# A change to a kernel

A Trainium2 kernel in Tile. Each change is traced through the code before it is run; then its result is given, and at the end why.

## The inputs

From the reference program:

~~~python
D_MODEL = 1024
BATCH = 1
SEQ = 1024
DEPTH = 1
D_ATTN = D_MODEL // 2
HEAD_DIM_A = 64
N_HEADS_A = D_ATTN // HEAD_DIM_A
DILATED_PAIRS = ((128, 1), (512, 4), (2048, 16))
D_REC = D_MODEL - D_ATTN
HGRN_EXPAND = 128
N_HEADS_R = D_REC // HGRN_EXPAND
HEAD_DIM_R = D_REC // N_HEADS_R
HGRN_CHUNK = 32
D_FORGET = N_HEADS_R * HGRN_EXPAND
D_IN = 3 * D_ATTN + 2 * D_FORGET + 2 * D_REC
N_EXPERTS = 32
TOP_K = 4
D_FF = D_MODEL
SWIGLU_LIMIT = 7.0
SWIGLU_ALPHA = 1.702
MOE_BLOCK = 128
EPS = 1e-6
kernel_name = "hymba_style_dilated_attn_hgrn2_moe_block"
_drawn_inputs = setup_inputs
def setup_inputs(seed: int = 0) -> dict:
    key = jax.random.key(seed)
    ks = jax.random.split(key, 20)
    def nrm(k, shape, scale):
        return jax.random.normal(k, shape, jnp.float32) * scale
    return {
        "x": nrm(ks[0], (BATCH, SEQ, D_MODEL), 1.0),
        "c": nrm(ks[1], (BATCH, D_MODEL), 1.0),
        "w_ada": nrm(ks[2], (DEPTH, D_MODEL, 6 * D_MODEL), 0.5 * D_MODEL ** -0.5),
        "b_ada": nrm(ks[3], (DEPTH, 6 * D_MODEL), 0.02),
        "g_pre_mix": 1.0 + nrm(ks[4], (DEPTH, D_MODEL), 0.05),
        "g_post_mix": 1.0 + nrm(ks[5], (DEPTH, D_MODEL), 0.05),
        "w_in": nrm(ks[6], (DEPTH, D_MODEL, D_IN), D_MODEL ** -0.5),
        "attn_norm_w": 1.0 + nrm(ks[7], (DEPTH, D_ATTN), 0.05),
        "hgrn_lb": nrm(ks[8], (DEPTH + 1, D_FORGET), 0.5),
        "hgrn_norm_w": 1.0 + nrm(ks[9], (DEPTH, D_REC), 0.05),
        "w_out": nrm(ks[10], (DEPTH, D_MODEL, D_MODEL), D_MODEL ** -0.5),
        "g_pre_ffn": 1.0 + nrm(ks[11], (DEPTH, D_MODEL), 0.05),
        "g_post_ffn": 1.0 + nrm(ks[12], (DEPTH, D_MODEL), 0.05),
        "w_router": nrm(ks[13], (DEPTH, D_MODEL, N_EXPERTS), D_MODEL ** -0.5),
        "b_router": nrm(ks[14], (DEPTH, N_EXPERTS), 0.01),
        "w_gu": nrm(ks[15], (DEPTH, N_EXPERTS, D_MODEL, 2 * D_FF), D_MODEL ** -0.5),
        "b_gu": nrm(ks[16], (DEPTH, N_EXPERTS, 2 * D_FF), 0.02),
        "w_down": nrm(ks[17], (DEPTH, N_EXPERTS, D_FF, D_MODEL), D_FF ** -0.5),
        "b_down": nrm(ks[18], (DEPTH, N_EXPERTS, D_MODEL), 0.02),
    }
def setup_inputs(seed=0):
    import zlib
    import numpy as np
    out = dict(_drawn_inputs(seed))
    spreads = {}
    factors = {'hgrn_lb': 2.836,
     'hgrn_norm_w': 2.939,
     'g_post_ffn': 4.264,
     'b_router': 2.699,
     'b_gu': 8.0,
     'b_down': 8.0}
    for name, (base, spread) in spreads.items():
        noise = np.random.default_rng([zlib.crc32(name.encode()), seed]).standard_normal(out[name].shape)
        drawn = base * np.exp(spread * noise) if base else spread * noise
        out[name] = __import__('jax').numpy.asarray(drawn.astype(out[name].dtype))
    for name, factor in factors.items():
        out[name] = (out[name] * factor).astype(out[name].dtype)
    return out
~~~

## The kernel

This version passes the check below. Parts that the changes do not touch are left out, as marked.

~~~python
from contextlib import ExitStack
from itertools import chain
import numpy as np
import concourse.bass as bass
import concourse.tile as tile
from concourse import mybir
from concourse.bass import ds
from concourse._compat import with_exitstack
F32 = mybir.dt.float32
F32R = mybir.dt.float32r
BF = mybir.dt.bfloat16
I32 = mybir.dt.int32
U32 = mybir.dt.uint32
AF = mybir.ActivationFunctionType
OP = mybir.AluOpType
AX = mybir.AxisListType
PSUM = bass.MemoryType.PSUM
DRAM = bass.MemoryType.DRAM
T, D, E, K, FF = 1024, 1024, 32, 4, 1024
NT, KT = T // 128, D // 128
HK = KT // 2
TRASH = 128
TROW = T + 128
CAPS = [352, 288, 256, 240, 224, 208, 200, 192, 180, 176, 164, 160, 152, 148, 144, 136] + [128] * 14 + [64] * 2
ROWS = 192
ORDER = [1, 30, 0, 31] + [k for i in range(2, 16) for k in (i, 14 + i)]
SYNC = mybir.DependencyInfo(mybir.DependencyClass.Sync, mybir.DependencyReason.DATA)
NOSYNC = mybir.DependencyInfo(mybir.DependencyClass.NoSync, mybir.DependencyReason.DATA)
class Ctx:
    pass
def consts(g, tc, cst, cm, wk):
    nc = tc.nc
    d = wk.tile([128, 128], F32, name="cdiff", tag="hf")
    nc.gpsimd.iota(d, pattern=[[1, 128]], base=0, channel_multiplier=-1,
                   allow_small_or_imprecise_dtypes=True)
    g.ident = cst.tile([128, 128], F32, name="ident")
    nc.vector.tensor_scalar(g.ident, d, 0.0, None, op0=OP.is_equal)
    g.fold = cm.tile([128, 32], F32, name="fold")
    nc.vector.tensor_add(g.fold, g.ident[:, 0:32], g.ident[:, 32:64])
    nc.vector.tensor_add(g.fold, g.fold, g.ident[:, 64:96])
    nc.vector.tensor_add(g.fold, g.fold, g.ident[:, 96:128])
    g.fold64 = cst.tile([128, 64], F32, name="fold64")
    nc.vector.tensor_add(g.fold64, g.ident[:, :64], g.ident[:, 64:])
    g.rows4 = cm.tile([4, 128], F32, name="rows4")
    nc.gpsimd.iota(g.rows4, pattern=[[1, 128]], base=0, channel_multiplier=-32,
                   allow_small_or_imprecise_dtypes=True)
    nc.vector.tensor_scalar(g.rows4, g.rows4, 0.0, None, op0=OP.is_equal)
    g.before = cm.tile([128, 128], BF, name="before")
    nc.vector.tensor_scalar(g.before, d, 0.0, None, op0=OP.is_gt)
    g.ones = cm.tile([128, 128], BF, name="ones")
    nc.vector.memset(g.ones, 1.0)
    g.iota32 = cst.tile([128, 32], F32, name="iota32")
    nc.gpsimd.iota(g.iota32, pattern=[[1, 32]], base=0, channel_multiplier=0,
                   allow_small_or_imprecise_dtypes=True)
    g.eoff = cm.tile([128, 32], F32, name="eoff")
    nc.gpsimd.iota(g.eoff, pattern=[[TROW, 32]], base=0, channel_multiplier=0,
                   allow_small_or_imprecise_dtypes=True)
    g.rev32 = cm.tile([128, 32], F32, name="rev32")
    nc.gpsimd.iota(g.rev32, pattern=[[-1, 32]], base=31, channel_multiplier=0,
                   allow_small_or_imprecise_dtypes=True)
    g.tok = cm.tile([128, NT], I32, name="tok")
    nc.gpsimd.iota(g.tok, pattern=[[128, NT]], base=0, channel_multiplier=1)
    g.ecol = cst.tile([64, 128], F32, name="ecol")
    g.ecol2 = cst.tile([64, 1], F32, name="ecol2")
    nc.gpsimd.iota(g.ecol2, pattern=[[0, 1]], base=0, channel_multiplier=1, allow_small_or_imprecise_dtypes=True)
    g.caps = cst.tile([64, E], F32, name="caps")
    k = 0
    while k < E:
        n = k
        while n < E and CAPS[n] == CAPS[k]:
            n += 1
        nc.gpsimd.memset(g.caps[:, k:n], float(CAPS[k]))
        k = n
    g.st8 = cst.tile([64, 8], F32, name="st8")
    nc.gpsimd.iota(g.st8, pattern=[[128, 8]], base=0, channel_multiplier=0, allow_small_or_imprecise_dtypes=True)
    for s in range(2):
        nc.gpsimd.iota(g.ecol[32 * s:32 * s + 32], pattern=[[0, 128]], base=0, channel_multiplier=1,
                       allow_small_or_imprecise_dtypes=True)
def moe_setup(g, tc, cst, wk, dram):
# ... lines 80 to 94 left out
    g.wr = cst.tile([128, KT, E], F32, name="wr")
# ... lines 96 to 104 left out
def moe_biases(g, tc, wp, wk):
    nc = tc.nc
    bg = wp.tile([64, 2 * FF], F32, name="bgraw", tag="raw")
# ... lines 108 to 111 left out
    nc.scalar.activation(g.bg, bg, AF.Copy)
    nc.vector.tensor_sub(g.bg[32:64], bg[32:64], g.bg[32:64].bitcast(F32))
def down_biases(g, tc, wk):
    nc = tc.nc
    raw = wk.tile([96, D], F32, name="bdraw", tag="pwl")
    for s in range(3):
        nc.scalar.dma_start(raw[32 * s:32 * s + 32], g.b_down[0])
    g.bd = wk.tile([96, D], F32R, name="bd", tag="wada")
    nc.vector.tensor_copy(g.bd, raw)
    nc.vector.tensor_sub(g.bd[64:96], raw[64:96], g.bd[64:96].bitcast(F32))
def router(g, tc, hT, sm, ps):
    nc = tc.nc
    p4 = ps.tile([128, 512], F32, name="pl4", tag="o")
    for kt in range(KT):
# ... lines 126 to 129 left out
    nc.scalar.activation(a4, p4[:, :128], AF.Copy)
# ... lines 131 to 133 left out
def router_consts(g, tc, cst, wk, sm, ps):
# ... lines 135 to 139 left out
    w = wk.tile([128, KT, 128], F32, name="shfw", tag="vt")
    nc.vector.tensor_copy(w, pt[:, :8, None].to_broadcast([128, KT, 128]))
# ... lines 142 to 184 left out
    for k in range(K):
        st = nc.gpsimd.indirect_dma_start(
            out=g.table[:, :], out_offset=bass.IndirectOffsetOnAxis(ap=di[:, k:k + 1], axis=0),
            in_=tk[:, k, :], in_offset=None)
        for o in g.scats:
            tc.declare_no_dep(st.ins, o, reason="each pair has its own row")
        g.scats.append(st.ins)
    nc.vector.tensor_copy(g.Msb, g.Msum)
    return oh, gate
def y_init(g, tc, t, oh, gate, sm, wk, ps):
    nc = tc.nc
    t2 = sm.tile([128, K, E], F32, name="tmp2")
    nc.vector.tensor_mul(t2, oh, gate[:, :, None].to_broadcast([128, K, E]))
    G = sm.tile([128, E], F32, name="G")
    nc.vector.tensor_reduce(G, t2.rearrange("p k e -> p e k"), AX.X, OP.add)
    g3 = sm.tile([128, 3, E], F32R, name="g3")
    nc.vector.tensor_copy(g3[:, 0], G)
    nc.vector.tensor_sub(g3[:, 1], G, g3[:, 0].bitcast(F32))
    nc.vector.tensor_copy(g3[:, 2], G)
    pt = ps.tile([128, 512], F32, name="pgt", tag="pa")
    nc.tensor.transpose(pt[:96, :128], g3.rearrange("p a e -> p (a e)").bitcast(F32), g.ident)
    gt = sm.tile([96, 128], F32R, name="gt")
    nc.vector.tensor_copy(gt, pt[:96, :128])
    yi = wk.tile([128, D], F32, name="yi", tag="vt")
    for hf in range(2):
        py = ps.tile([128, 512], F32, name="py", tag="pa")
        nc.tensor.matmul(py, gt, g.bd[:, hf * 512:(hf + 1) * 512], start=True, stop=True)
        nc.scalar.activation(yi[:, hf * 512:(hf + 1) * 512], py, AF.Copy)
    nc.scalar.dma_start(g.yacc[t * 128:(t + 1) * 128, :], yi)
def sort_experts(g, tc, cst, sm, ps):
    nc = tc.nc
    pc = ps.tile([128, 512], F32, name="pc", tag="o")
    nc.tensor.matmul(pc[:, :E], g.ones, g.Msb, start=True, stop=True)
    key = sm.tile([128, E], F32, name="key")
    nc.vector.scalar_tensor_tensor(key, pc[:, :E], 32.0, g.rev32, op0=OP.mult, op1=OP.add)
    g.ids = cst.tile([128, E], F32, name="ids")
    g.idi = cst.tile([128, E], U32, name="idi")
    g.srt = cst.tile([128, E], F32, name="srt")
    for r in range(4):
        s = slice(8 * r, 8 * r + 8)
        nc.vector.max(g.srt[:, s], key)
        nc.vector.max_index(g.idi[:, s], g.srt[:, s], key)
        if r < 3:
            k2 = sm.tile([128, E], F32, name=f"key{r}")
            nc.vector.match_replace(k2, g.srt[:, s], key, -1.0)
            key = k2
    nc.vector.tensor_copy(g.ids, g.idi)
def split(g, tc, raw, wp):
# ... lines 233 to 240 stand in the diff
        nc.tensor.matmul(out, xh[:, k0 + i, :], wh[:, i, :], start=start and i == 0, stop=False)
        nc.tensor.matmul(out, xl[:, k0 + i, :], wh[:, i, :], start=False, stop=False)
    for i in range(HK):
        nc.tensor.matmul(out, xh[:, k0 + i, :], wl[:, i, :], start=False, stop=stop and i == HK - 1)
def transpose_split(g, tc, src, th, tl, k0, n, ps):
    nc = tc.nc
    pt = ps.tile([128, 512], F32, name="pts", tag="tp")
    for a in range(n):
        nc.tensor.transpose(pt[:, a * 128:(a + 1) * 128], src[:, a * 128:(a + 1) * 128], g.ident)
    hv = th[:, k0:k0 + n, :].rearrange("p a b -> p (a b)")
    nc.scalar.activation(hv, pt[:, :n * 128], AF.Copy)
    nc.vector.tensor_sub(tl[:, k0:k0 + n, :].rearrange("p a b -> p (a b)"), pt[:, :n * 128], hv.bitcast(F32))
def load_gu(g, nc, raw, e, c, s):
    v = g.w_gu[0, ds(e, 1)].rearrange("o (k p) f -> (o p) k f", p=128)[:, s * HK:(s + 1) * HK]
    return [nc.sync.dma_start(raw[:, :, a * 256:(a + 1) * 256], v[:, :, a * FF + c * 256:a * FF + (c + 1) * 256])
            for a in range(2)]
def load_dn(g, nc, raw, e, c, s):
    v = g.w_down[0, ds(e, 1)].rearrange("o (k p) f -> (o p) k f", p=128)[:, s * HK:(s + 1) * HK]
    return [nc.sync.dma_start(raw, v[:, :, c * 512:(c + 1) * 512])]
def swiglu(nc, wk, p):
    n = p.shape[1] // 2
    gm = wk.tile([128, n], F32, name="gm", tag="gm")
    nc.vector.tensor_scalar_min(gm, p[:, :n], 7.0)
    lc = wk.tile([128, n], F32, name="lc", tag="lc")
    nc.vector.tensor_scalar(lc, p[:, n:], 7.0, -7.0, op0=OP.min, op1=OP.max)
    sg = wk.tile([128, n], F32, name="sg", tag="sga")
    nc.scalar.activation(sg, gm, AF.Sigmoid, scale=1.702)
    nc.vector.tensor_mul(gm, gm, sg)
    act = wk.tile([128, n], F32, name="act", tag="act")
    nc.vector.scalar_tensor_tensor(act, lc, 1.0, gm, op0=OP.add, op1=OP.mult)
    return act
class Expert:
    def __init__(self, g, tc, k, pools):
        self.g, self.tc, self.k, self.n = g, tc, k, CAPS[k]
        self.wp, self.wk, self.sm, self.ps = pools
        self.blocks = [(o, min(128, self.n - o)) for o in range(0, self.n, 128)]
    def piece(self, load, c, s):
        raw = self.wp.tile([128, HK, 512], F32, name="raw", tag="raw")
        loads = load(self.g, self.tc.nc, raw, self.es, c, s)
        if self.g.pieces < 2:
            first = (self.g.scats[-1], self.g.gathered)[self.g.pieces]
            for x in loads:
                self.tc.add_manual_dep(x.ins, first.name, SYNC, reason="the first rows come first")
        self.g.pieces += 1
        return split(self.g, self.tc, raw, self.wp)
    def down_rows(self, c, side, m):
        nc = self.tc.nc
        nb = len(self.blocks)
        if c == 0:
            self.y = [self.wk.tile([128, D], F32, name="y", tag="row") for _ in range(nb)]
        p = []
        for j in range(nb):
            if j % 2 == 0:
                pp = self.ps.tile([128, 2, 512], F32, name="pd", tag="mm")
            p.append(pp[:, j % 2])
        for s in range(2):
            wh, wl = self.piece(load_dn, c, s)
            for j, (o, r) in enumerate(self.blocks):
                for a, w in ((0, wh), (1, wh), (0, wl)):
                    for i in range(HK):
                        nc.tensor.matmul(p[j][:r], m(j, a, s * HK + i), w[:, i, :], start=s + a + i == 0 and w is wh,
                                         stop=s == 1 and w is wl and i == HK - 1)
            side()
        for j, (o, r) in enumerate(self.blocks):
            nc.scalar.activation(self.y[j][:r, c * 512:(c + 1) * 512], p[j][:r], AF.Copy,
                                 scale=self.tab[:r, j, 1:2].bitcast(F32))
        if c == 1:
            scatter_rows(self, self.y)
class Few(Expert):
    def prep(self):
        nc, g = self.tc.nc, self.g
        get_table(self)
        xg, = gather_rows(self)
        self.xh = self.wk.tile([128, KT, 128], F32R, name="xh", tag="xh")
        self.xl = self.wk.tile([128, KT, 128], F32R, name="xl", tag="xl")
        self.sel = self.sm.tile([64, 128], F32R, name="sel", bufs=2)
        nc.vector.tensor_scalar(self.sel, g.ecol, g.ids[:64, self.k:self.k + 1], None, op0=OP.is_equal)
        self.ah = self.wk.tile([128, KT, 128], F32R, name="ah", tag="ah")
        self.al = self.wk.tile([128, KT, 128], F32R, name="al", tag="al")
        for hf in range(2):
            yield
            transpose_split(g, self.tc, xg[:, hf * 512:(hf + 1) * 512], self.xh, self.xl, 4 * hf, 4, self.ps)
    def gu(self, c, side):
        nc, g = self.tc.nc, self.g
        p = self.ps.tile([128, 2, 512], F32, name="pg", tag="mm")[:, 0]
        for s in range(2):
            wh, wl = self.piece(load_gu, c, s)
            gemm3(nc, p, self.xh, self.xl, s * HK, wh, wl, s == 0, False)
            if s == 1:
                nc.tensor.matmul(p, self.sel, g.bg.rearrange("p (s f) -> p s f", s=2)[:, :, c * 256:(c + 1) * 256],
                                 start=False, stop=True)
            side()
        act = swiglu(nc, self.wk, p)
# ... lines 334 to 339 left out
class Half(Few):
    def prep(self):
# ... lines 342 to 344 left out
        self.x = self.wk.tile([128, KT, 2, 64], F32R, name="xs", tag="xh")
        self.sel = self.sm.tile([64, 128], F32R, name="sel", bufs=2)
        nc.vector.tensor_scalar(self.sel, g.ecol, g.ids[:64, self.k:self.k + 1], None, op0=OP.is_equal)
        self.a = self.wk.tile([128, KT, 2, 64], F32R, name="as", tag="ah")
        yield
        pt = self.ps.tile([128, 512], F32, name="pxs", tag="tp")
        for kt in range(KT):
            nc.tensor.transpose(pt[:, kt * 64:(kt + 1) * 64], xg[:64, kt * 128:(kt + 1) * 128], g.ident[:64, :64])
        self.parts(self.x, pt.rearrange("p (k n) -> p k n", k=KT))
    def parts(self, dst, src):
        nc = self.tc.nc
        nc.scalar.activation(dst[:, :, 0], src, AF.Copy)
        nc.vector.tensor_sub(dst[:, :, 1], src, dst[:, :, 0].bitcast(F32))
    def gemm(self, p, m, k0, wh, wl, start, stop):
        nc = self.tc.nc
        for i in range(HK):
            nc.tensor.matmul(p, m[:, k0 + i].rearrange("p a b -> p (a b)"), wh[:, i, :], start=start and i == 0,
                             stop=False, skip_group_check=True)
        for i in range(HK):
            nc.tensor.matmul(p[:64], m[:, k0 + i, 0], wl[:, i, :], start=False, stop=stop and i == HK - 1,
                             skip_group_check=True)
    def gu(self, c, side):
        nc, g = self.tc.nc, self.g
        p = self.ps.tile([128, 2, 512], F32, name="pgs", tag="mm")[:, 0]
        for s in range(2):
            wh, wl = self.piece(load_gu, c, s)
            self.gemm(p, self.x, s * HK, wh, wl, s == 0, False)
# ... lines 372 to 377 left out
        nc.scalar.activation(ev, p, AF.Copy)
# ... lines 379 to 387 left out
    def down(self, c, side):
# ... lines 389 to 392 left out
        for s in range(2):
            wh, wl = self.piece(load_dn, c, s)
            self.gemm(p, self.a, s * HK, wh, wl, s == 0, s == 1)
            side()
        nc.scalar.activation(self.y[0][:, c * 512:(c + 1) * 512], p, AF.Copy, scale=self.tab[:, 0, 1:2].bitcast(F32))
        if c == 1:
            for o in (0, 64):
                scatter(self, self.tab[:64, 0, 0:1], self.y[0][o:o + 64])
class Many(Expert):
    def prep(self):
        nc, g, n = self.tc.nc, self.g, self.n
        self.two = 2 * n <= 512
        get_table(self)
        self.x = self.wk.tile([128, KT, 2, n], F32R, name="xb", tag="xb")
        self.a = self.wk.tile([128, KT, 2, n], F32R, name="ab", tag="ab")
        rows = gather_rows(self)
        br = self.sm.tile([16, 128], F32, name="br", bufs=1)
        nc.gpsimd.dma_start(br, g.b_gu[0, ds(self.eg, 1)].rearrange("o (a f) -> (o a) f", f=128))
        for hf in range(2):
            for (o, r), xg in zip(self.blocks, rows):
                yield
                pt = self.ps.tile([128, 512], F32, name="pxb", tag="tp")
                for a in range(4):
                    k0 = (4 * hf + a) * 128
                    nc.tensor.transpose(pt[:, a * r:(a + 1) * r], xg[:r, k0:k0 + 128], g.ident[:r, :r])
                pv = pt[:, :4 * r].rearrange("p (a b) -> p a b", b=r)
                hv = self.x[:, 4 * hf:4 * hf + 4, 0, o:o + r]
                nc.scalar.activation(hv, pv, AF.Copy)
                nc.vector.tensor_sub(self.x[:, 4 * hf:4 * hf + 4, 1, o:o + r], pv, hv.bitcast(F32))
        yield
        pt = self.ps.tile([128, 512], F32, name="pbb", tag="tp")
        nc.tensor.transpose(pt[:, :16], br, g.ident[:16, :16])
        self.bias = self.sm.tile([128, 16], F32, name="bcol", bufs=2)
        nc.vector.tensor_copy(self.bias, pt[:, :16])
    def gemm(self, p, m, wh, wl, s, cols):
        nc, n = self.tc.nc, self.n
        hi, lo = [], []
        for i in range(HK):
            k = s * HK + i
            if self.two:
                hi.append((p[:, :2 * n], wh[:, i, cols], m[:, k].rearrange("p a b -> p (a b)")))
            else:
                hi.append((p[:, :n], wh[:, i, cols], m[:, k, 0]))
                hi.append((p[:, :n], wh[:, i, cols], m[:, k, 1]))
            lo.append((p[:, :n], wl[:, i, cols], m[:, k, 0]))
        seq = hi + lo if s == 0 else lo + hi
        for j, (o, w, x) in enumerate(seq):
            nc.tensor.matmul(o, w, x, start=s == 0 and j == 0, stop=s == 1 and j == len(seq) - 1,
                             skip_group_check=True)
    def gu(self, c, side):
        nc, g, n = self.tc.nc, self.g, self.n
        p = [self.ps.tile([128, 2, 512], F32, name="pgb", tag="mm") for _ in range(2)]
        for s in range(2):
            wh, wl = self.piece(load_gu, c, s)
            for t in range(2):
                for h in range(2):
                    c0 = h * 256 + t * 128
                    self.gemm(p[t][:, h], self.x, wh, wl, s, slice(c0, c0 + 128))
            side()
        gl = self.wk.tile([128, 2, 2, n], F32, name="gl", tag="gl")
        for t in range(2):
            for h in range(2):
                j = 8 * h + 2 * c + t
                src = p[t][:, h, n:2 * n] if self.two else p[t][:, h, :n]
                nc.scalar.activation(gl[:, t, h], src, AF.Identity, bias=self.bias[:, j:j + 1])
            if self.two:
                nc.vector.tensor_add(gl[:, t], gl[:, t], p[t][:, :, :n])
        sg = self.wk.tile([128, 2, n], F32, name="sgb", tag="sg")
        ft = slice(2 * c, 2 * c + 2)
        nc.vector.tensor_scalar_min(gl[:, :, 0], gl[:, :, 0], 7.0)
        nc.scalar.activation(sg, gl[:, :, 0], AF.Sigmoid, scale=1.702)
        nc.vector.tensor_scalar(gl[:, :, 1], gl[:, :, 1], 7.0, -7.0, op0=OP.min, op1=OP.max)
        nc.vector.tensor_mul(sg, sg, gl[:, :, 0])
        nc.vector.scalar_tensor_tensor(sg, gl[:, :, 1], 1.0, sg, op0=OP.add, op1=OP.mult)
        nc.scalar.activation(self.a[:, ft, 0], sg, AF.Copy)
        nc.vector.tensor_sub(self.a[:, ft, 1], sg, self.a[:, ft, 0].bitcast(F32))
    def down(self, c, side):
        nc, g, n = self.tc.nc, self.g, self.n
        if n >= ROWS and len(self.blocks) < 3:
            return self.down_rows(c, side, lambda j, a, kt: self.a[:, kt, a, 128 * j:128 * j + self.blocks[j][1]])
        if c == 0:
            self.y = [self.wk.tile([128, D], F32, name="y", tag="row") for _ in self.blocks]
        p = [self.ps.tile([128, 2, 512], F32, name="pdb", tag="mm") for _ in range(2)]
        for s in range(2):
            wh, wl = self.piece(load_dn, c, s)
            for t in range(4):
                self.gemm(p[t // 2][:, t % 2], self.a, wh, wl, s, slice(t * 128, (t + 1) * 128))
            side()
        yt = self.wk.tile([128, 4, n], F32, name="yt", tag="gl")
        for t in range(2):
            ts = slice(2 * t, 2 * t + 2)
            if self.two:
                nc.scalar.activation(yt[:, ts], p[t][:, :, n:2 * n], AF.Copy)
                nc.vector.tensor_add(yt[:, ts], yt[:, ts], p[t][:, :, :n])
            else:
                nc.scalar.activation(yt[:, ts], p[t][:, :, :n], AF.Copy)
        def finish():
            for j, (o, r) in enumerate(self.blocks):
                yield
                pt = self.ps.tile([128, 512], F32, name="pyb", tag="tp")
                for t in range(4):
                    nc.tensor.transpose(pt[:r, t * 128:(t + 1) * 128], yt[:, t, o:o + r], g.ident)
                nc.scalar.activation(self.y[j][:r, c * 512:(c + 1) * 512], pt[:r, :], AF.Copy,
                                     scale=self.tab[:r, j, 1:2].bitcast(F32))
            if c == 1:
                scatter_rows(self, self.y)
        return finish()
def get_table(b):
    nc, g = b.tc.nc, b.g
    nb = (b.n + 127) // 128
    b.es = nc.sync.value_load(g.idi[0:1, b.k:b.k + 1], min_val=0, max_val=E - 1)
    b.eg = nc.gpsimd.value_load(g.idi[0:1, b.k:b.k + 1], min_val=0, max_val=E - 1)
    b.tab = g.cst.tile([128, 3, 2], I32, name="tab", bufs=3)
    q, e = (nc.gpsimd, b.eg) if g.gathered else (nc.sync, b.es)
    rows = g.table.rearrange("(e b p) w -> e p b w", e=E, p=128)[ds(e, 1), :, :nb, :]
    n = min(128, b.n)
    for o in range(0, 128, n):
        ld = q.dma_start(b.tab[o:o + n, :nb, :], rows[:, :n].rearrange("o p b w -> (o p) b w"))
        if g.gathered:
            b.tc.add_manual_dep(ld.ins, g.gathered.name, NOSYNC, reason="one expert's rows after the other's")
def gather_rows(b):
    nc, g = b.tc.nc, b.g
    out = []
    for j in range((b.n + 127) // 128):
        r = min(128, b.n - 128 * j)
        xg = b.wk.tile([128, D], F32, name="xg", tag="row")
        ga = nc.gpsimd.indirect_dma_start(
            out=xg[:r], out_offset=None, in_=g.hrows[:, :],
            in_offset=bass.IndirectOffsetOnAxis(ap=b.tab[:r, j, 0:1], axis=0))
        out.append(xg)
    g.gathered = ga.ins
    return out
def scatter(b, rows, y):
# ... lines 526 to 531 left out
class Side:
    def __init__(self):
        self.todo, self.now = [], 0
    def add(self, steps, wait=1):
        if steps is not None:
# ... lines 537 to 543 left out
    def step(self):
        if next(self.todo[0][0], self) is self:
            self.todo.pop(0)
    def until(self, steps):
        while any(x is steps for x, _ in self.todo):
            self.step()
def moe(g, tc, wp, wk, sm, ps):
    g.pieces, g.gathered = 0, None
    todo = [(Many if CAPS[k] > 128 else Few if CAPS[k] > 64 else Half)(g, tc, k, (wp, wk, sm, ps)) for k in ORDER]
# ... lines 553 to 558 left out
    moe_biases(g, tc, wp, wk)
# ... lines 560 to 592 left out
def rstd_sqrt(nc, sm, out, ssq, n, shape, name, bufs=None):
    kw = {} if bufs is None else {"bufs": bufs}
# ... lines 595 to 641 left out
def ada(g, tc, cst, wk, sm, ps, dram):
# ... lines 643 to 645 left out
    cs = wk.tile([8, 128], F32, name="cs", tag="oo")
    nc.scalar.activation(cs, cr, AF.Sigmoid)
    nc.vector.tensor_mul(cs, cs, cr)
    pt = ps.tile([128, 512], F32, name="pct", tag="tp")
    nc.tensor.transpose(pt[:, :8], cs, g.ident[:8, :8])
# ... lines 651 to 655 left out
def ada_group(g, tc, q, wk, sm, ps):
    nc = tc.nc
    for s in range(2):
        c0 = q * 2048 + s * 1024
        acc = wk.tile([128, 1024], F32, name="acc", tag="acc")
        for kt in range(KT):
# ... lines 662 to 677 left out
        for j in range(2):
            r = slice(32 * j, 32 * j + 1)
# ... lines 680 to 682 left out
def ada_third(g, tc, w, wk, ps):
# ... lines 684 to 689 left out
    for kt in range(KT):
        for j in range(4):
            nc.tensor.matmul(pa[32 * j:32 * j + 1, :], g.cT[:, kt:kt + 1],
                             w[kt // 4][:, kt % 4, j * 512:(j + 1) * 512], start=False, stop=kt == KT - 1,
                             skip_group_check=True)
    nc.scalar.activation(modr[:, :256], pa[:, :256], AF.Copy)
# ... lines 696 to 717 left out
def turn_x(g, tc, xs, wk, sm, ps, early, evac):
# ... lines 719 to 728 left out
    if early:
        for a, x in enumerate(xs):
            nc.scalar.activation(x, x, AF.Copy, scale=r[:, a:a + 1])
# ... lines 732 to 736 left out
    for kt in range(KT):
# ... lines 738 to 745 left out
def make_h(g, tc, cst, big, wk, sm, ps, between):
# ... lines 747 to 749 left out
    for kt in range(KT):
        nc.sync.dma_start(w[kt // 4][:, kt % 4, :], g.w_ada[0, kt * 128:(kt + 1) * 128, 0:2048])
    def keep(kt, pt):
        if kt % 2:
            nc.scalar.activation(g.y[kt][:, :512], pt, AF.Copy)
# ... lines 755 to 762 left out
    g.hh = big.tile([128, KT, T], F32R, name="hh", tag="bh")
    g.hl = big.tile([128, KT, T], F32R, name="hl", tag="bl")
    def finish(kt, src, hf):
        hs = slice(hf * 512, (hf + 1) * 512)
        full = g.y[kt][:, hs]
        if hf == 0 and kt % 2:
            nc.gpsimd.tensor_scalar(full, src, g.scm[:, kt:kt + 1], g.shm[:, kt:kt + 1], op0=OP.mult, op1=OP.add)
        else:
            nc.scalar.activation(full, src, AF.Identity, bias=g.shm[:, kt:kt + 1], scale=g.scm[:, kt:kt + 1])
        if kt % 4 == 3 or (hf == 0 and kt % 4):
            nc.scalar.activation(g.hh[:, kt, hs], full, AF.Copy)
        else:
            nc.vector.tensor_copy(g.hh[:, kt, hs], full)
        nc.vector.tensor_sub(g.hl[:, kt, hs], full, g.hh[:, kt, hs].bitcast(F32))
    late = turn_x(g, tc, x1, wk, sm, ps, False, lambda kt, pt: finish(kt, pt, 1))
    for kt in range(KT):
        finish(kt, g.y[kt][:, :512], 0)
        if kt == 7:
            next(late)
    for _ in late:
        pass
def vec_cols(g, tc, cst, wk, sm, ps):
    nc = tc.nc
    rows = wk.tile([24, 128], F32, name="vrows", tag="oo")
    nc.sync.dma_start(rows[0:8], g.g_pre_mix.rearrange("o (k p) -> (o k) p", p=128))
    nc.sync.dma_start(rows[8:12], g.attn_norm_w.rearrange("o (k p) -> (o k) p", p=128))
    nc.sync.dma_start(rows[12:16], g.hgrn_norm_w.rearrange("o (k p) -> (o k) p", p=128))
    nc.sync.dma_start(rows[16:24], g.hgrn_lb.rearrange("o (k p) -> (o k) p", p=128))
    pt = ps.tile([128, 512], F32, name="pvt", tag="tp")
    nc.tensor.transpose(pt[:, :24], rows, g.ident[:24, :24])
    v = cst.tile([128, 24], F32, name="vcols")
    nc.vector.tensor_copy(v, pt[:, :24])
    g.gpre, g.anw, g.hnw = v[:, 0:8], v[:, 8:12], v[:, 12:16]
    m = sm.tile([128, 4], F32, name="lbm")
    nc.vector.tensor_max(m, v[:, 16:20], v[:, 20:24])
    e = sm.tile([128, 2, 4], F32, name="lbe")
    for s in range(2):
        nc.vector.tensor_sub(e[:, s], v[:, 16 + 4 * s:20 + 4 * s], m)
    nc.scalar.activation(e, e, AF.Exp)
    nc.vector.tensor_add(m, e[:, 0], e[:, 1])
    nc.vector.reciprocal(m, m)
    g.lb = cst.tile([128, 4], F32, name="lb")
    g.lb1 = cst.tile([128, 4], F32, name="lb1")
    nc.vector.tensor_mul(g.lb, e[:, 0], m)
    nc.vector.tensor_scalar(g.lb1, g.lb, -1.0, 1.0, op0=OP.mult, op1=OP.add)
def proj_weights(g, tc, fb, wk):
    nc = tc.nc
    raw = wk.tile([128, KT, 128], F32, name="wraw", tag="wraw")
    nc.sync.dma_start(raw, g.w_in[0].rearrange("(k p) f -> p k f", p=128)[:, :, fb * 128:(fb + 1) * 128])
    wh = wk.tile([128, KT, 128], F32R, name="pwh", tag="pwh")
    wl = wk.tile([128, KT, 128], F32R, name="pwl", tag="pwl")
    nc.scalar.activation(wh, raw, AF.Copy)
    nc.vector.tensor_sub(wl, raw, wh.bitcast(F32))
    return wh, wl
def proj(g, tc, fb, wk, ps, evac):
    nc = tc.nc
    early, g.first = g.first, None
    wh, wl = early or proj_weights(g, tc, fb, wk)
    for hf in range(2):
        p = ps.tile([128, 512], F32, name="pp", tag="mm")
        hs = slice(hf * 512, (hf + 1) * 512)
        parts = ((wh, g.hh), (wh, g.hl), (wl, g.hh))
        order = [(a, b, kt) for a, b in parts for kt in range(KT)]
        if early:
            order.sort(key=lambda x: x[2])
        for n, (a, b, kt) in enumerate(order):
            nc.tensor.matmul(p, a[:, kt, :], b[:, kt, hs], start=n == 0, stop=n == 3 * KT - 1)
        evac(p, hf)
def tok_major(g, tc, src, dst, ps, eng):
    nc = tc.nc
    for hf in range(2):
        pt = ps.tile([128, 512], F32, name="ptm", tag="tp")
        for a in range(4):
            i = 4 * hf + a
            nc.tensor.transpose(pt[:, a * 128:(a + 1) * 128], src[:, i * 128:(i + 1) * 128], g.ident)
        d = dst[:, 4 * hf:4 * hf + 4, :].rearrange("p a b -> p (a b)")
        if eng == "act":
            nc.scalar.activation(d, pt, AF.Copy)
        else:
            nc.vector.tensor_copy(d, pt)
def hgrn_consts(g, tc, cst, wk):
    nc = tc.nc
    d = wk.tile([128, 128], F32, name="hdist", tag="vt")
    nc.gpsimd.iota(d, pattern=[[1, 128]], base=0, channel_multiplier=-1, allow_small_or_imprecise_dtypes=True)
    nc.vector.tensor_scalar(d, d, 0.0, None, op0=OP.is_ge)
    g.hmask = cst.tile([128, 128], mybir.dt.uint8, name="hmask")
    nc.vector.tensor_copy(g.hmask, d)
    g.at = []
    for i in range(2):
        z = cst.tile([128, 128], F32, name=f"at{i}")
        nc.vector.memset(z, 0.0)
        g.at.append(z)
def hgrn_unit(g, tc, r, wk, sm, ps):
    nc = tc.nc
    f = wk.tile([128, T], F32, name="hf_f", tag="pj")
    def ev_f(p, hf):
        hs = slice(hf * 512, (hf + 1) * 512)
        s = nc.scalar.activation(f[:, hs], p, AF.Sigmoid)
        tc.add_manual_dep(s.ins, g.xroot.name, NOSYNC, reason="table set")
    proj(g, tc, 16 + r, wk, ps, ev_f)
    nc.vector.tensor_scalar(f, f, g.lb1[:, r:r + 1], g.lb[:, r:r + 1], op0=OP.mult, op1=OP.add)
# ... lines 864 to 877 left out
    nc.scalar.activation(kk[:, :, 0], f4[:, :, 0], AF.Copy)
    nc.vector.tensor_mul(kk[:, :, 1:2], f4[:, :, 0:1], decay(1, 1))
    nc.scalar.activation(kk[:, :, 2], f4[:, :, 1], AF.Copy)
    nc.vector.tensor_mul(kk[:, :, 3:5], kk[:, :, 1:3], decay(2, 2))
    nc.scalar.activation(kk[:, :, 5], f4[:, :, 2], AF.Copy)
# ... lines 883 to 892 left out
    def ev_q(p, hf):
        hs = slice(hf * 512, (hf + 1) * 512)
# ... lines 895 to 902 left out
    def ev_v(p, hf):
        nc.scalar.activation(vT[:, hf * 512:(hf + 1) * 512], p, AF.Copy)
# ... lines 905 to 908 left out
    def ev_g(p, hf):
        hs = slice(hf * 512, (hf + 1) * 512)
# ... lines 911 to 916 left out
    for i in range(NT):
        isl = slice(i * 128, (i + 1) * 128)
        pa = ps.tile([128, 512], F32, name="pat", tag="tp")
        nc.tensor.matmul(pa[:, :128], ke[:, isl], q[:, isl], start=True, stop=True, skip_group_check=True)
        for c in range(1, 4):
            cs = slice(32 * c, 32 * c + 32)
            nc.tensor.matmul(pa[:32 * c, cs], kk[:, i, c * (c - 1) // 2:c * (c + 1) // 2],
# ... lines 924 to 945 left out
    for hf in range(2):
# ... lines 947 to 949 left out
        hs = slice(hf * 512, (hf + 1) * 512)
# ... lines 951 to 953 left out
def attn_unit(g, tc, u, wk, sm, ps):
    nc = tc.nc
    tl, last = [], []
    for w in range(3):
        x = wk.tile([128, T], F32, name=f"a_{w}", tag="pj")
        def ev(p, hf, x=x, w=w):
# ... lines 960 to 962 left out
            last.append(nc.scalar.activation(d, p, AF.Copy).ins)
# ... lines 964 to 973 left out
    for ch, m in ((0, 128), (1, 64)):
# ... lines 975 to 978 left out
        nc.scalar.activation(far[:m, ch].rearrange("p r d -> p (r d)"), pt[:m], AF.Copy)
    y = g.y[u]
    for gr in range(4):
# ... lines 982 to 984 left out
        for hh in range(2):
            hs = slice(64 * hh, 64 * hh + 64)
# ... lines 987 to 991 left out
            for qi in range(2):
# ... lines 993 to 1001 left out
                if fw:
                    for r in range(4):
                        rr = slice(32 * r, 32 * r + 32)
# ... lines 1005 to 1020 left out
                nc.scalar.activation(pt_sb[:, s0:qi + 2, qi, :],
                                     pt[:, :nw].rearrange("p (a b) -> p a b", b=128), AF.Copy)
# ... lines 1023 to 1034 left out
        for s, qa, qb in near:
            for hh in range(2):
                hs = slice(64 * hh, 64 * hh + 64)
                nc.tensor.matmul(po[hs, qa * 128:qb * 128], v[:, j0 + s, hs], pts[hh][:, s, qa:qb, :],
                                 start=s == 1, stop=gr == 0 and s == 2, skip_group_check=True)
        for ch, m in fars:
            for r in range(4):
                for hh in range(2):
                    hs = slice(64 * hh, 64 * hh + 64)
# ... lines 1044 to 1064 left out
        py = ps.tile([128, 512], F32, name="psY", tag="pa")
# ... lines 1066 to 1084 left out
def wout_split(g, tc, big, wk):
    nc = tc.nc
    g.oh = big.tile([128, KT, D], F32R, name="woh", tag="bh")
    g.ol = big.tile([128, KT, D], F32R, name="wol", tag="bl")
    for kt in range(KT):
        raw = wk.tile([128, D], F32, name="oraw", tag="wraw")
        nc.sync.dma_start(raw, g.w_out[0, kt * 128:(kt + 1) * 128, :])
        nc.scalar.activation(g.oh[:, kt, :], raw, AF.Copy)
        nc.gpsimd.tensor_sub(g.ol[:, kt, :], raw, g.oh[:, kt, :].bitcast(F32))
def mix_out_tile(g, tc, t, wk, sm, ps):
    nc = tc.nc
    tsl = slice(t * 128, (t + 1) * 128)
    ysp = wk.tile([128, 2, KT, 128], F32R, name="ysp", tag="pt", bufs=2)
    for kt in range(KT):
        nc.scalar.activation(ysp[:, 0, kt, :], g.y[kt][:, tsl], AF.Copy)
# ... lines 1100 to 1104 left out
    halves = [slice(hf * 512, (hf + 1) * 512) for hf in range(2)]
    for hf, cs in enumerate(halves):
        p = ps.tile([128, 512], F32, name="pwo", tag=("mm", "s")[t % 2])
        n = 0
        for a, b in ((0, g.oh), (1, g.oh), (0, g.ol)):
            for kt in range(KT):
                nc.tensor.matmul(p, ysp[:, a, kt, :], b[:, kt, cs], start=n == 0, stop=n == 3 * KT - 1)
# ... lines 1112 to 1114 left out
        nc.vector.tensor_mul(y[:, cs], p, g.gm[:, cs])
# ... lines 1116 to 1122 left out
    hT = wk.tile([128, KT, 128], F32, name="rhT", tag="pj")
    for hf, cs in enumerate(halves):
        nc.vector.scalar_tensor_tensor(x[:, cs], y[:, cs], r, x[:, cs], op0=OP.mult, op1=OP.add)
        nc.vector.tensor_mul(u[:, cs], x[:, cs], g.scf[:, cs])
        jk = wk.tile([128, 512], F32, name="o_jk", tag="hf")
        nc.scalar.activation(jk, x[:, cs], AF.Square, accum_out=sq2[:, hf:hf + 1])
# ... lines 1129 to 1132 left out
        nc.scalar.activation(hT[:, 4 * hf:4 * hf + 4, :].rearrange("p a b -> p (a b)"), pt, AF.Copy)
# ... lines 1134 to 1156 left out
def final(g, tc, wp, wk, sm):
    nc = tc.nc
    for t in range(0, NT, 2):
        ys = []
        sq = sm.tile([128, 2], F32, name="f_sq", bufs=2)
        for a in range(2):
            y = wp.tile([128, D], F32, name="fy", tag=("raw", "wh", "raw", "wl")[(t + a) % 4])
# ... lines 1164 to 1221 left out
def overflow(g, tc, wp, wk, sm, ps):
    nc = tc.nc
    n = nc.values_load(g.nov[0:1, 0:1], min_val=0, max_val=64)
    with tc.For_i(0, n, 1) as i:
# ... lines 1226 to 1238 left out
        xt = wk.tile([128, KT, 128], F32, name="xt", tag="xh")
        for hf in range(2):
            turn(xg[:, hf * 512:(hf + 1) * 512], xt, 4 * hf, 4)
        bias = wp.tile([1, 2 * FF], F32, name="bias1", tag="raw")
# ... lines 1243 to 1245 left out
        at = wk.tile([128, KT, 128], F32, name="avt", tag="ah")
        y = wk.tile([128, D], F32, name="yv", tag="row")
        for c in range(4):
# ... lines 1249 to 1251 left out
            for s in range(2):
                raw = wp.tile([128, HK, 512], F32, name="raw", tag="raw")
                load_gu(g, nc, raw, es, c, s)
                for k in range(HK):
                    nc.tensor.matmul(p, xt[:, s * HK + k, :], raw[:, k, :], start=False,
# ... lines 1257 to 1259 left out
        for c in range(2):
            p = ps.tile([128, 512], F32, name="pdv", tag="mm")
            for s in range(2):
                raw = wp.tile([128, HK, 512], F32, name="raw", tag="raw")
                load_dn(g, nc, raw, es, c, s)
                for k in range(HK):
                    nc.tensor.matmul(p, at[:, s * HK + k, :], raw[:, k, :], start=s == 0 and k == 0,
                                     stop=s == 1 and k == HK - 1)
            nc.scalar.activation(y[:, c * 512:(c + 1) * 512], p, AF.Copy, scale=tab[:, 0, 1:2].bitcast(F32))
# ... lines 1269 to 1271 left out
class Pool:
    def __init__(self, pool, bufs):
        self.pool, self.bufs = pool, bufs
    def tile(self, shape, dtype, name=None, tag=None, bufs=None):
        bufs = bufs or self.bufs.get(tag)
        kw = {} if bufs is None else {"bufs": bufs}
        return self.pool.tile(shape, dtype, name=name, tag=tag, **kw)
@with_exitstack
def layer(ctx: ExitStack, tc: tile.TileContext, args):
    g = Ctx()
    for n, a in args.items():
        setattr(g, n, a)
    cst = ctx.enter_context(tc.tile_pool(name="cst", bufs=1))
    g.cst = cst
    dram = ctx.enter_context(tc.tile_pool(name="dram", bufs=1, space=DRAM))
    with ExitStack() as mx:
        ps = Pool(mx.enter_context(tc.tile_pool(name="ps", bufs=1, space=PSUM)),
                  {"mm": 2, "s": 2, "tp": 2, "o": 1, "pa": 1})
        big = mx.enter_context(tc.tile_pool(name="big", bufs=1))
        yp = mx.enter_context(tc.tile_pool(name="yp", bufs=1))
        wk = Pool(mx.enter_context(tc.tile_pool(name="wk", bufs=1)),
                  {"pj": 5, "w": 3, "vt": 1, "pt": 2, "wraw": 2, "wada": 1, "acc": 1, "oo": 2, "kk": 1, "pwh": 2, "pwl": 2, "hf": 1})
        cm = mx.enter_context(tc.tile_pool(name="cm", bufs=1))
        sm = mx.enter_context(tc.tile_pool(name="sm", bufs=1))
        consts(g, tc, cst, cm, wk)
        ada(g, tc, cm, wk, sm, ps, dram)
        vec_cols(g, tc, cm, wk, sm, ps)
        g.y = [yp.tile([128, T], F32, name=f"y{k}") for k in range(KT)]
        def masks():
            hgrn_consts(g, tc, cm, wk)
            attn_bias(g, tc, cm, wk)
        make_h(g, tc, cm, big, wk, sm, ps, masks)
        g.side = chain(*(ada_group(g, tc, q, wk, sm, ps) for q in (1, 2)))
        for r in range(NHR):
            hgrn_unit(g, tc, r, wk, sm, ps)
            if r == 0:
                moe_setup(g, tc, cm, wk, dram)
        for u in range(NHA):
            attn_unit(g, tc, u, wk, sm, ps)
        for _ in g.side:
            pass
        wout_split(g, tc, big, wk)
        bcast_rows(g, tc, wk)
        down_biases(g, tc, wk)
        router_consts(g, tc, cm, wk, sm, ps)
        rows = [mix_out_tile(g, tc, t, wk, sm, ps) for t in range(NT)]
        for t in range(NT + 1):
            if t:
                next(rows[t - 1])
            if t < NT:
                next(rows[t])
            if t:
                next(rows[t - 1])
            if t == NT:
                sort_experts(g, tc, cst, sm, ps)
            if t > 1:
                next(rows[t - 2], None)
        next(rows[-1], None)
    ps = Pool(ctx.enter_context(tc.tile_pool(name="ps2", bufs=1, space=PSUM)), {"mm": 3, "tp": 2})
    wp = Pool(ctx.enter_context(tc.tile_pool(name="wp", bufs=1)), {"raw": 4, "wh": 3, "wl": 3})
    wk = Pool(ctx.enter_context(tc.tile_pool(name="wk2", bufs=1)),
              {"row": 6, "xh": 1, "xl": 1, "ah": 1, "al": 1, "xb": 1, "ab": 1, "gl": 2, "sg": 1,
               "gm": 1, "sga": 1, "lc": 1, "act": 1})
    sm = ctx.enter_context(tc.tile_pool(name="sm2", bufs=1))
    moe(g, tc, wp, wk, sm, ps)
    overflow(g, tc, wp, wk, sm, ps)
    final_load(g, tc, wk, sm)
    final(g, tc, wp, wk, sm)
_INS = ["x", "c", "w_ada", "b_ada", "g_pre_mix", "g_post_mix", "w_in", "attn_norm_w", "hgrn_lb", "hgrn_norm_w",
        "w_out", "g_pre_ffn", "g_post_ffn", "w_router", "b_router", "w_gu", "b_gu", "w_down", "b_down"]
def kernel(**inputs):
    import concourse.bacc as bacc
    from concourse.bass_utils import run_bass_kernel_spmd
    nc = bacc.Bacc("TRN2", target_bir_lowering=False, num_devices=1)
    arrays, args = {}, {}
    for name in _INS:
        a = np.ascontiguousarray(inputs[name])
        arrays[f"in_{name}_dram"] = a
        args[name] = nc.dram_tensor(f"in_{name}_dram", a.shape, mybir.dt.from_np(a.dtype),
                                    kind="ExternalInput").ap()
    args["out"] = nc.dram_tensor("out_0_dram", (1, T, D), F32, kind="ExternalOutput").ap()
    with tile.TileContext(nc) as tc:
        layer(tc, args)
    r = run_bass_kernel_spmd(nc, [arrays], core_ids=[0])
    return r.results[0]["out_0_dram"]
~~~

## The check

Each version is built for the chip and then run in the instruction-level simulator with its race detector on. The run must end, and the outputs must be finite and agree with the reference within bounds. A version can fail by a data race, a semaphore race, a deadlock, NaN or inf, wrong values, a read of memory that it has not written, or a refusal by the build. The simulator fills memory that was never written with NaN and refuses most reads of bytes that still belong to an earlier tile. Tile gives a tile its slot at its first write; tiles of one tag take their slots in the order in which the code first writes them, while other ready work may be reordered; a deadlock over slots is found when the kernel is built. The race detector takes semaphore waits and drains, with what follows from them, as order. Queue order serves between TensorE's matmuls and transposes, except in the row-tile case below; on another engine it does not order a compute instruction's write after an earlier compute instruction's read, whatever the distance. It also counts as data races, when nothing orders them, two engines on one PSUM bank and 32-partition quadrant, reads included; two matmuls from different row tiles of one tiling mode into one bank and quadrant; and two Pool instructions in which different Q7 cores both read or both write the same 16 partitions, the cores being counted from each operand's start partition. A wait on an engine's compute instruction covers its earlier compute instructions. Most reads of SBUF or PSUM bytes last written under another tensor's name are refused, padding included.

## Change 1, to the kernel above

~~~diff
--- before.py
+++ after.py
@@ -233,8 +233,12 @@
     nc = tc.nc
     wh = wp.tile([128, HK, 512], F32R, name="wh", tag="wh")
     wl = wp.tile([128, HK, 512], F32R, name="wl", tag="wl")
-    nc.scalar.activation(wh, raw, AF.Copy)
-    nc.vector.tensor_sub(wl, raw, wh.bitcast(F32))
+    nc.scalar.activation(wh[:, 0:1], raw[:, 0:1], AF.Copy)
+    nc.vector.tensor_sub(wl[:, 0:2], raw[:, 0:2], wh[:, 0:2].bitcast(F32))
+    nc.scalar.activation(wh[:, 1:2], raw[:, 1:2], AF.Copy)
+    nc.scalar.activation(wh[:, 2:3], raw[:, 2:3], AF.Copy)
+    nc.vector.tensor_sub(wl[:, 2:4], raw[:, 2:4], wh[:, 2:4].bitcast(F32))
+    nc.scalar.activation(wh[:, 3:4], raw[:, 3:4], AF.Copy)
     return wh, wl
 def gemm3(nc, out, xh, xl, k0, wh, wl, start, stop):
     for i in range(HK):
~~~

### Trace

1. The diff has one hunk, inside `split`.
 - The ScalarE copy `nc.scalar.activation(wh, raw, AF.Copy)` over [128, 4, 512] becomes four copies, one per index of the HK axis: 0:1, 1:2, 2:3, 3:4.
 - The VectorE subtraction `nc.vector.tensor_sub(wl, raw, wh.bitcast(F32))` becomes two, over 0:2 and 2:4.
 - The new program order is copy 0, sub 0:2, copy 1, copy 2, sub 2:4, copy 3.
 - Tags touched are "raw" (4 slots), "wh" (3) and "wl" (3), all SBUF. No PSUM, no new tag, no hand-written semaphore, no shape of a tile.

2. Legality of the operands. HK = KT // 2 = 4, so the slices 0:1 to 3:4 cover the axis exactly once and 0:2 with 2:4 cover `wl` exactly once. Each copy is [128, 1, 512], each subtraction [128, 2, 512], and both subtraction inputs start at partition 0. Byte offsets along a partition are multiples of 512 * 4 = 2048, so the 4-byte alignment holds. `.bitcast(F32)` on a slice of an F32R tile keeps the shape. Nothing here is refused for shape or memory.

3. Space. `wh` and `wl` keep 4 * 512 * 4 = 8192 bytes per partition in three slots each. No growth, so no sum is needed.

4. Final contents of `wh`. After the four copies all of 0, 1, 2 and 3 are written, so the matmuls in `gemm3` that read `wh[:, i, :]` for i = 0..3 find every index. Their dependencies come from the accesses in program order, and all four copies stand before them. The `wh` operand itself is therefore complete.

5. Contents of `wl`: who writes the bytes each subtraction reads? Subtraction 0:2 reads `raw[:, 0:2]`, written by the DMAs in `load_gu` or `load_dn`, which cover all k of the piece (two column halves of 256, or one of 512). That input is in place. It also reads `wh[:, 0:2]`. Index 0 is written by the copy on the line above. Index 1 is written by `nc.scalar.activation(wh[:, 1:2], raw[:, 1:2], AF.Copy)`, which stands on the line below.

6. Could scheduling put the copy of index 1 first anyway? Dependencies are tracked from the traced order: a read followed by a write of the same bytes is a write-after-read. So the copy of index 1 is made to follow the subtraction, with a wait, since the two run on different engines. The wait forbids the hoped-for order instead of giving it. It also means that no race arises from the pair: the order is fixed, and it is the wrong one.

7. What do the bytes of index 1 hold on the first trip? `wh = wp.tile(...)` takes its slot at its first write, the copy of index 0, which fills bytes 0..2047 of 8192. Bytes 2048..4095 are read next by the subtraction. On the first piece (`g.pieces` 0, first of ORDER, k = 1) no earlier `wh` from `split` exists. The pool "wp" opens after the pools of the mixing stage close, so these bytes are either never written or last written under another tensor's name. Both are a read of bytes this tile has not written, and both are refused.

8. A middle trip, piece 3: `wh` reuses the first slot of three. Bytes of index 1 belong to the `wh` of piece 0, an earlier tile, so the read is refused there too. The last piece behaves likewise.

9. Second subtraction: it reads `wh[:, 2:4]`. Index 2 is written just above; index 3 by the copy just below. The same fault at bytes 6144..8191, met later than the first.

10. Can this hang instead? The subtraction waits for `raw` and copy 0; copy 1 waits for the subtraction; copy 3 waits for the second subtraction. The chain has no return edge, and slots are claimed in the same order as before. No cycle follows.

11. Weighing. Step 7 is certain on every schedule and is met at the first piece. Were the read not refused, `wl` of indices 1 and 3 would be NaN or wrong, but that comes after the access itself. The forecast is a read of memory not written by this tile, at the first subtraction over `wh[:, 0:2]`.

Verdict before the run: it reads memory that it has not written, or goes out of bounds (chance of passing: 2 in 100).

### Result

The version read memory that it had not written, or went out of bounds.

~~~text
RuntimeError: Attempt to read data for sbuf tensor wh_6900 (id: 1043) accessed memory that's potentially conflicting with
  - wol_5005 (line 1092, id: 664)
~~~

## Trying a fix

Step 7 found this fault: `wh_6900` is a `wh` tile of `split`, and `wol_5005` is the mixing stage's tile whose bytes it inherits, unwritten at index 1. Step 9 names the twin at index 3. Each subtraction has to stand below both copies whose indices it reads.

~~~diff
--- before.py
+++ after.py
@@ -235,9 +235,9 @@
     wl = wp.tile([128, HK, 512], F32R, name="wl", tag="wl")
     nc.scalar.activation(wh[:, 0:1], raw[:, 0:1], AF.Copy)
+    nc.scalar.activation(wh[:, 1:2], raw[:, 1:2], AF.Copy)
     nc.vector.tensor_sub(wl[:, 0:2], raw[:, 0:2], wh[:, 0:2].bitcast(F32))
-    nc.scalar.activation(wh[:, 1:2], raw[:, 1:2], AF.Copy)
     nc.scalar.activation(wh[:, 2:3], raw[:, 2:3], AF.Copy)
+    nc.scalar.activation(wh[:, 3:4], raw[:, 3:4], AF.Copy)
     nc.vector.tensor_sub(wl[:, 2:4], raw[:, 2:4], wh[:, 2:4].bitcast(F32))
-    nc.scalar.activation(wh[:, 3:4], raw[:, 3:4], AF.Copy)
     return wh, wl
 def gemm3(nc, out, xh, xl, k0, wh, wl, start, stop):
~~~

Copies 0 and 1 now precede the subtraction over 0:2, and copies 2 and 3 the one over 2:4, so every byte read from `wh` belongs to this tile and is written. The four copies and two subtractions stay. Slots are claimed in the same order, `wh` before `wl`, and no tile grows. The remaining risk is a different schedule from six instructions per piece in place of two, which is small because Tile places the waits. Chance of passing: 95 in 100.

The patched version passed the check.

The run confirms the cause: with copies 1 and 3 moved above the subtractions that read them, the check passes. The patch cures the fault and adds only the order that these reads need. Four copies and two subtractions stay, and the subtraction over 0:2 need not wait for copies 2 and 3. No run tested either of the two moves alone, and the patched version was not run on a chip.

## Why change 1 failed

The deciding rule is the check's: most reads of bytes last written under another tensor's name are refused, and this subtraction's read of `wh` is one of them. Dependencies follow the traced order, so a copy printed below the read cannot supply it. Before the change, one full copy stood before one full subtraction.

A chip would be harmed too: by the code, `wl` at indices 1 and 3 becomes `raw` minus stale bytes and goes into the matmuls as the low part. Not run on a chip.

The trace in hindsight. Steps 5 to 7 decided it, and they hold. Step 7 left open whether the bytes were never written or were another tensor's; the message settles the latter, but gives neither the piece nor the index. Step 9's second fault was real in the code, though the run stopped on one read; the patched version mends both pairs. Step 8's later trips were not reached in the failing run.

To carry over. When a whole-tile producer or consumer is cut into pieces, compare each consumer's slice with the union of the producer slices printed above it, because Tile orders by the traced order and will not move a later write ahead of the read.
